# A change to a kernel

A Trainium2 kernel in raw Bass. Each change is traced through the code before it is run; then its result is given, and at the end why.

## The inputs

From the reference program:

~~~python
D_MODEL = 1024
BATCH = 1
SEQ = 256
DEPTH = 1
MIX_WIDTH = D_MODEL
CONV_CH = MIX_WIDTH // 2
RWKV_CH = MIX_WIDTH - CONV_CH
RWKV_HEAD = 64
RWKV_HEADS = RWKV_CH // RWKV_HEAD
CONV_WIDTH = 31
LORA_W = 64
LORA_A = 64
LORA_G = 128
RWKV_PROJ = 3 * RWKV_CH + LORA_W + LORA_A + LORA_G
IN_PROJ = 2 * CONV_CH + RWKV_PROJ
RWKV_SPLITS = [RWKV_CH, 2 * RWKV_CH, 3 * RWKV_CH, 3 * RWKV_CH + LORA_W, 3 * RWKV_CH + LORA_W + LORA_A]
PEER_HEADS = 8
PEER_NKEYS = 128
PEER_EXPERTS = PEER_NKEYS * PEER_NKEYS
PEER_DQ = 256
PEER_TOPK = 16
PEER_CHUNK = 128
RMS_EPS = 1e-6
LN_EPS = 1e-5
GN_EPS = 64e-5
F32 = jnp.float32
HEAD_DIM = 128
DSA_HEADS = 4
MOBA_HEADS = 4
IDX_HEADS = 8
IDX_DIM = 64
DSA_TOPK_MAX = 256
MOBA_BLOCK = 256
MOBA_TOPK = 3
D_FF = -(-8 * D_MODEL // 768) * 256
ROPE_THETA = 10000.0
EPS = 1e-6
NEG = -1e30
DSA_Q_BLOCK = 128
MOBA_Q_BLOCK = 32
DSA_W = DSA_HEADS * HEAD_DIM
MOBA_W = MOBA_HEADS * HEAD_DIM
IN_W = sum(IN_SIZES)
N_MOD = 6
def setup_inputs(seed=0):
    out = dict(first_inputs(seed))
    for name, value in second_inputs(seed + 1).items():
        if name != "x":
            out[name + "_2"] = value
    return out
def setup_inputs(seed=0):
    import zlib
    import numpy as np
    out = dict(_drawn_inputs(seed))
    spreads = {}
    factors = {'norm_mix_g': 4.509,
     'conv_dw_b': 5.268,
     'conv_ln_w': 6.759,
     'conv_ln_b': 6.914,
     'rwkv_w2': 2.905,
     'rwkv_a0': 4.147,
     'rwkv_k_k': 3.416,
     'rwkv_k_a': 3.591,
     'rwkv_gn_w': 7.424,
     'rwkv_gn_b': 7.369,
     'norm_ffn_g': 8.0,
     'g_mix_norm_2': 5.077,
     'g_ffn_norm_2': 4.07,
     'g_q_dsa_2': 8.0,
     'g_k_dsa_2': 8.0,
     'g_q_moba_2': 8.0,
     'g_k_moba_2': 8.0}
    for name, (base, spread) in spreads.items():
        noise = np.random.default_rng([zlib.crc32(name.encode()), seed]).standard_normal(out[name].shape)
        drawn = base * np.exp(spread * noise) if base else spread * noise
        out[name] = __import__('jax').numpy.asarray(drawn.astype(out[name].dtype))
    for name, factor in factors.items():
        out[name] = (out[name] * factor).astype(out[name].dtype)
    return out
~~~

## The kernel

This version passes the check below. Parts that the changes do not touch are left out, as marked.

~~~python
from contextlib import ExitStack
import numpy as np
import concourse.bass as bass
from concourse import mybir
ALU = mybir.AluOpType
ACT = mybir.ActivationFunctionType
F32 = mybir.dt.float32
U32 = mybir.dt.uint32
F32R = mybir.dt.float32r
AX_X = mybir.AxisListType.X
P = 128
D = 1024
KT = D // P
T = 256
TT = T // P
# ... lines 16 to 50 left out
SLOTS = {}
_n = 0
for _name, _w in [("ada", 4), ("w_in", 6), ("ada2", 2), ("lora", 1), ("ada3", 6), ("mod2", 12), ("w_out", 2),
                  ("w_q", 4),
                  ("w_in2", 10), ("rope", 1), ("gates", 2), ("w_br", 2), ("w_out2", 2), ("w_gu", 11), ("w_down", 8)]:
    SLOTS[_name] = (_n, _w)
# ... lines 57 to 96 left out
def build(nc, xT_in, vecs_in, consts_in, slots_in, experts_in, out):
    with ExitStack() as ctx:
# ... lines 99 to 102 left out
        psum = [ctx.enter_context(nc.psum_tensor(f"bank{i}", [P, 512], F32)) for i in range(8)]
# ... lines 104 to 106 left out
        uT = sb("uT", [P, KT, T])
# ... lines 108 to 123 left out
        def area(at, *shape, rounded=False):
            n = int(np.prod(shape))
            assert at + n <= ARENA, (at, shape)
            a = arena[:, at:at + n]
            if rounded:
                a = nc.alloc_sbuf_tensor_at(f"rounded{at}", [P, n], F32R, offset=arena_at + 4 * at)[:, :]
            if len(shape) == 1:
                return a
            names = "abcde"[:len(shape)]
            kw = {k: s for k, s in zip(names[1:], shape[1:])}
            return a.rearrange(f"p ({' '.join(names)}) -> p {' '.join(names)}", **kw)
# ... lines 135 to 142 left out
        def slot(n, width=512, kts=KT, rounded=False):
            return (ring_r if rounded else ring)[:, n % RING, 0:kts * width].rearrange("p (k n) -> p k n", k=kts)
        def wait_slot(eng, n):
            eng.wait_ge(slot_loaded[n % RING], 16 * (n // RING + 1))
# ... lines 147 to 153 left out
        def after(name, part=None):
            o, w = SLOTS[name]
# ... lines 156 to 172 left out
        GV = [(0, SLOTS[n][0] + i) for n in ("ada", "ada2", "ada3") for i in range(SLOTS[n][1])]
        GV += [(1, SLOTS["mod2"][0] + i) for i in range(12)]
# ... lines 175 to 179 left out
        def pe_mod_row(pe, q):
# ... lines 181 to 186 left out
            for k in range(KT):
                g = 32 * (k % 4)
                ins = pe.matmul(psum[row_bank(q)][g:g + 32, :], csil[:, which, k, :], slot(n)[:, k, :],
# ... lines 190 to 217 left out
        def act_squares(act, ready):
            for k in range(KT):
                ready(k)
                act.activation(uT[:, k, :], xT[:, k, :], ACT.Square).then_inc(nm_sq, 1)
        def pe_sum_squares(pe):
            for k in range(KT):
                pe.wait_ge(nm_sq, KT * norms[0] + k + 1)
                ins = pe.matmul(psum[0][:, 0:T], ones, uT[:, k, :], start=(k == 0), stop=(k == KT - 1))
            ins.then_inc(nm_ms, 1)
        class Norm:
# ... lines 228 to 235 left out
            def act(self, act, split, rooted=False):
                if not rooted:
                    self.act_rstd(act)
                split.act_hi(act, 0)
                for k in range(KT + 2):
                    if k < KT:
                        act.wait_ge(nm_n, KT * self.n + k + 1)
                        act.activation(uT[:, k, :], uT[:, k, :], ACT.Identity,
# ... lines 244 to 248 left out
                for i in range(1, LEAD):
                    split.act_hi(act, i)
            def dve(self, dve, split):
                dve.wait_ge(nm_rstd, 2 * self.n + 2)
                for k in range(KT):
                    dve.scalar_tensor_tensor(uT[:, k, :], xT[:, k, :], self.gains[:, k:k + 1], self.root,
                                             ALU.mult, ALU.mult).then_inc(nm_n, 1)
                    if k == 2:
                        split.dve_lo(dve, 0)
                split.dve_x(dve)
                for i in range(1, LEAD):
                    split.dve_lo(dve, i)
# ... lines 261 to 312 left out
        class Split:
            count = xcount = 0
            def __init__(self, pieces, kts, x, at, mm, buffers=6, x_split=None):
                self.base, self.xbase = Split.count, Split.xcount
                Split.count += len(pieces)
                Split.xcount += 0 if x_split else x.shape[1] // 2
# ... lines 319 to 321 left out
                if x_split:
                    self.xh, self.xl = x_split
                else:
                    n = x.shape[1]
                    self.xh = area(at, n, T, rounded=True)
                    self.xl = area(at + n * T, n, T, rounded=True)
            def weights(self, i, rounded=False):
                n, width, col, _ = self.pieces[i]
                return slot(n, width, self.kts, rounded)[:, :, col:col + P]
            def act_x_pair(self, act, k):
                act.copy(self.xh[:, k:k + 2], self.x[:, k:k + 2]).then_inc(split_xhi, 1)
# ... lines 333 to 335 left out
            def dve_x(self, dve):
                for k in range(0, self.x.shape[1], 2):
                    dve.wait_ge(split_xhi, self.xbase + k // 2 + 1)
                    dve.tensor_tensor(self.xl[:, k:k + 2], self.x[:, k:k + 2], self.xh[:, k:k + 2],
                                      ALU.subtract).then_inc(split_xlo, 1)
            def act_hi(self, act, i):
                if i < len(self.pieces):
                    wait_slot(act, self.pieces[i][0])
                    if i >= self.buffers:
                        act.wait_ge(self.mm, self.pieces[i - self.buffers][3] + 1)
                    act.copy(self.hi[:, i % self.buffers], self.weights(i)).then_inc(split_hi, 1)
            def dve_lo(self, dve, i):
                if i < len(self.pieces):
                    dve.wait_ge(split_hi, self.base + i + 1)
                    dve.tensor_tensor(self.weights(i, True), self.weights(i), self.hi[:, i % self.buffers],
                                      ALU.subtract).then_inc(split_lo, 1)
            def act_start(self, act):
                self.act_hi(act, 0)
                self.act_x(act)
                for i in range(1, LEAD):
                    self.act_hi(act, i)
            def dve_start(self, dve):
                self.dve_lo(dve, 0)
                self.dve_x(dve)
                for i in range(1, LEAD):
                    self.dve_lo(dve, i)
            def pe_products(self, pe, i, dst, first_x=0, wait_x=True):
                pe.wait_ge(split_lo, self.base + i + 1)
                hi, lo = self.hi[:, i % self.buffers], self.weights(i, True)
                for k in range(self.kts):
                    if wait_x and k % 2 == 0:
                        pe.wait_ge(split_xlo, self.xbase + (first_x + k) // 2 + 1)
                    xh, xl = self.xh[:, first_x + k, :], self.xl[:, first_x + k, :]
                    pe.matmul(dst, hi[:, k, :], xh, start=(k == 0), stop=False)
                    pe.matmul(dst, hi[:, k, :], xl, start=False, stop=False)
                    ins = pe.matmul(dst, lo[:, k, :], xh, start=False, stop=(k == self.kts - 1))
                return ins
# ... lines 373 to 379 left out
        win = Split([(SLOTS["w_in"][0] + s, 512, col, i) for i, (s, col) in enumerate(w_in_tiles[:SPLIT])],
                    KT, uT, 10496, in_mm)
        with nc.Block() as block:
# ... lines 383 to 390 left out
            def _(pe):
                for i, (s, col) in enumerate(w_in_tiles):
# ... lines 393 to 395 left out
                    if i < SPLIT:
                        ins = win.pe_products(pe, i, dst)
                    else:
                        n = SLOTS["w_in"][0] + s
                        if col == 0:
                            wait_slot(pe, n)
                        for k in range(KT):
                            ins = pe.matmul(dst, slot(n)[:, k, col:col + P], uT[:, k, :], start=(k == 0), stop=(k == KT - 1))
# ... lines 404 to 415 left out
            def _(act):
                s0 = SLOTS["w_in"][0]
                mix_norm.act(act, win, rooted=True)
                for i in range(22):
                    win.act_hi(act, i + LEAD)
# ... lines 421 to 440 left out
            def _(dve):
                v = chain("v", dve, seq_v)
                mix_norm.dve(dve, win)
                for i in range(LEAD, SPLIT):
                    win.dve_lo(dve, i)
# ... lines 446 to 484 left out
        T2, T3, T4 = uT[:, 0:4, :], uT[:, 4:8, :], mixT[:, 4:8, :]
# ... lines 486 to 490 left out
        rw = {x: sem("rw_" + x) for x in ("zero", "xs", "th", "sg", "lora", "sigw", "a", "g", "ld", "L", "D", "sq",
                                          "ss", "nrm", "kap", "bs", "ks", "rs", "rk", "bonus", "gout", "ssmax")}
        with nc.Block() as block:
# ... lines 494 to 508 left out
            def _(dve):
# ... lines 510 to 542 left out
                for ct in range(CT):
                    dve.tensor_tensor(RH[:, ct, :, 0, :], by_chunk(T4)[:, ct], dec[:, ct, :, 0:C], ALU.mult).then_inc(rw["kap"], 1)
                    dve.tensor_tensor(RH[:, ct, :, 1, :], by_chunk(r)[:, ct], dec[:, ct, :, 1:], ALU.mult).then_inc(rw["rs"], 1)
# ... lines 546 to 555 left out
            def _(act):
# ... lines 557 to 586 left out
                act.wait_ge(rw["rs"], CT)
# ... lines 588 to 596 left out
            def _(pe):
                n = SLOTS["lora"][0]
# ... lines 599 to 651 left out
        Ybd = uT[:, :, :].rearrange("p a (d x) -> p (a d) x", d=2).rearrange("p (c e) x -> p c e x", c=NC)
# ... lines 653 to 902 left out
        def residual_block(tag, name, tiles, rhs, gates, load, at, width=512, kts=KT, buffers=6, x_split=None,
                           squares=True):
            mm, ev = sem(tag + "_mm"), sem(tag + "_ev")
            s0 = SLOTS[name][0]
            sp3 = Split([(s0 + s, width, col, i) for i, (s, col) in enumerate(tiles)], kts, rhs, at, mm, buffers,
                        x_split)
            with nc.Block() as block:
# ... lines 910 to 913 left out
                def _(pe):
                    for i in range(len(tiles)):
                        sp3.pe_products(pe, i, psum[i][:, 0:T], wait_x=not x_split).then_inc(mm, 1)
# ... lines 917 to 919 left out
                def _(act):
                    sp3.act_hi(act, 0)
                    if not x_split:
                        sp3.act_x(act)
                    for i in range(1, LEAD):
                        sp3.act_hi(act, i)
                    for i in range(len(tiles)):
                        sp3.act_hi(act, i + LEAD)
                        if squares:
                            act.wait_ge(ev, i + 1)
                            act.activation(uT[:, i, :], xT[:, i, :], ACT.Square).then_inc(nm_sq, 1)
                @block.vector
                def _(dve):
                    sp3.dve_lo(dve, 0)
                    if not x_split:
                        sp3.dve_x(dve)
                    for i in range(1, LEAD):
                        sp3.dve_lo(dve, i)
                    for i, (s, _) in enumerate(tiles):
                        sp3.dve_lo(dve, i + LEAD)
                        dve.wait_ge(mm, i + 1)
                        dve.scalar_tensor_tensor(xT[:, i, :], psum[i][:, 0:T], gates[:, i:i + 1], xT[:, i, :],
# ... lines 942 to 964 left out
        temps = uT[:, :, :].rearrange("p a t -> p (a t)")
# ... lines 966 to 986 left out
        wq = Split([(SLOTS["w_q"][0] + i // 4, 512, (i % 4) * P, i) for i in range(NHP)], KT, uT, 2048, wq_mm,
                   buffers=4)
        def q_tile(i):
            return slot(SLOTS["w_q"][0] + i // 4)[:, 0:TT, (i % 4) * P:(i % 4 + 1) * P]
# ... lines 991 to 997 left out
        with nc.Block() as block:
            @block.sync
            def _(sp):
                sp.dma_start(mixT[:, :, :].rearrange("p a t -> p (a t)"), slots_in[KEYS_AT][:, 0:NHP * NKEYS]
                             ).then_inc(keys_loaded, 16)
                load_slots(sp, after("w_out"), SLOTS["w_in2"][0])
                last = NROW - 1
                sp.wait_ge(row_loaded[last % GRING], 16 * (last // GRING + 1))
                load_slots(sp, SLOTS["w_in2"][0], after("w_q"))
# ... lines 1007 to 1020 left out
            def _(pe):
                def piece(i):
                    if i >= 2:
                        pe.wait_ge(wq_ev, i - 1)
                    wq.pe_products(pe, i, psum[4 + i % 2][:, 0:T]).then_inc(wq_mm, 1)
# ... lines 1026 to 1044 left out
                def out_sums(tt):
                    for k in range(KT):
                        pe.wait_ge(px_sq, KT * tt + k + 1)
                        pe.matmul(psum[0][:, half_tile(tt)], ones, uT[:, k, half_tile(tt)],
# ... lines 1049 to 1053 left out
                for k in range(KT):
                    pe.wait_ge(nm_shift, shifted[0] + k + 1)
                    for tt in range(TT):
                        ins = pe.transpose(psum[2 * tt + k // 4][:, (k % 4) * P:(k % 4 + 1) * P],
                                           uT[:, k, half_tile(tt)], ident)
# ... lines 1059 to 1092 left out
            def _(act):
# ... lines 1094 to 1099 left out
                def squares(tt):
                    for k in range(KT):
                        act.wait_ge(px_out, KT * tt + k + 1)
                        act.activation(uT[:, k, half_tile(tt)], xT[:, k, half_tile(tt)], ACT.Square,
                                       scale=D ** -0.5).then_inc(px_sq, 1)
                ffn_norm.act(act, wq)
                wq.act_hi(act, 3)
# ... lines 1107 to 1112 left out
                wq.act_hi(act, 4)
                wq.act_hi(act, 5)
# ... lines 1115 to 1117 left out
                for h in range(HEADS):
                    for tt in range(TT):
                        for k in range(TOPK):
                            r, n = row_of(h, tt, k), tt * TOPK + k
                            if h < HEADS - 2:
                                if n == 7:
                                    q_out(2 * h + 4)
                                    wq.act_hi(act, 2 * h + 6)
                                if n == 15:
                                    q_out(2 * h + 5)
                                    wq.act_hi(act, 2 * h + 7)
# ... lines 1129 to 1148 left out
            def _(dve):
# ... lines 1150 to 1168 left out
                def key_step(h, s):
                    if s == 0:
                        dve.wait_ge(sc_mm, h + 1)
                        if h % 2:
                            dve.sem_inc(slot_used[(SLOTS["w_q"][0] + h // 2) % RING], 1)
# ... lines 1174 to 1202 left out
                def gates(h):
# ... lines 1204 to 1227 left out
                wq.dve_lo(dve, 3)
# ... lines 1229 to 1238 left out
                wq.dve_lo(dve, 4)
                wq.dve_lo(dve, 5)
                gates(0)
                before = None
                for h in range(HEADS):
                    for tt in range(TT):
                        for k in range(TOPK):
# ... lines 1246 to 1270 left out
                            if n == 18:
                                wq.dve_lo(dve, 2 * h + 6)
                            if n == 22:
                                wq.dve_lo(dve, 2 * h + 7)
                            if n == 24:
                                gates(h + 1)
# ... lines 1277 to 1303 left out
        items += [item("weight", 4, tt, wi[:, tt, :], scale=IDX_SCALE) for tt in range(TT)]
        items += [item("feat", 5, i * P, qk[:, 8 + i, :]) for i in range(4)]
        items += [item("feat", 6, i * P, qk[:, 12 + i, :]) for i in range(4)]
        items += [item("token", 7, tt, vtok[:, 1, tt, :]) for tt in range(TT)]
        items += [item("feat", 8 + i // 4, (i % 4) * P, sgate[:, i, :], ACT.Sigmoid) for i in range(8)]
        i2_mm, i2_ev = sem("i2_mm"), sem("i2_ev")
        i2_feat = [n for n, it in enumerate(items) if it[0] == "feat"]
        wi2 = Split([(SLOTS["w_in2"][0] + items[n][1], 512, items[n][2], n) for n in i2_feat], KT, uT, 11552, i2_mm)
        whi = area(21792, KT, CH, rounded=True)
        tok_hi, tok_lo = sem("tok_hi"), sem("tok_lo")
        TOKENS = (2, 7)
        def act_token(act, s, half):
            n, k = SLOTS["w_in2"][0] + s, slice(4 * half, 4 * half + 4)
            wait_slot(act, n)
            act.copy(whi[:, k, :], slot(n)[:, k, :]).then_inc(tok_hi, 1)
        def dve_token(dve, s, half):
            n, k = SLOTS["w_in2"][0] + s, slice(4 * half, 4 * half + 4)
            dve.wait_ge(tok_hi, 2 * TOKENS.index(s) + half + 1)
            dve.tensor_tensor(slot(n, rounded=True)[:, k, :], slot(n)[:, k, :], whi[:, k, :],
                              ALU.subtract).then_inc(tok_lo, 1)
        with nc.Block() as block:
            @block.sync
            def _(sp):
                load_slots(sp, after("w_q"), after("w_in2"))
            @block.tensor
            def _(pe):
                s0 = SLOTS["w_in2"][0]
                for n, (kind, s, col, *_) in enumerate(items):
                    if n == 0 or items[n - 1][1] != s:
                        wait_slot(pe, s0 + s)
                    if n >= 8:
                        pe.wait_ge(i2_ev, n - 7)
                    bank, w = psum[n % 8], slot(s0 + s)
                    if kind == "feat":
                        wi2.pe_products(pe, i2_feat.index(n), bank[:, 0:T]).then_inc(i2_mm, 1)
                        continue
                    cols = slice(col * P, (col + 1) * P)
                    for k in range(KT):
                        if kind == "weight":
                            ins = pe.matmul(bank[:, 0:HEADS], uT[:, k, cols], w[:, k, P:P + HEADS],
                                            start=(k == 0), stop=(k == KT - 1))
                            continue
                        if k % 4 == 0:
                            pe.wait_ge(tok_lo, 2 * TOKENS.index(s) + k // 4 + 1)
                        xh, xl = wi2.xh[:, k, cols], wi2.xl[:, k, cols]
                        pe.matmul(bank[:, :], xh, whi[:, k, :], start=(k == 0), stop=False)
                        pe.matmul(bank[:, :], xl, whi[:, k, :], start=False, stop=False)
                        ins = pe.matmul(bank[:, :], xh, slot(s0 + s, rounded=True)[:, k, :], start=False, stop=(k == KT - 1))
                    ins.then_inc(i2_mm, 1)
            @block.scalar
            def _(act):
                s0 = SLOTS["w_in2"][0]
                mix2_norm.act(act, wi2, rooted=True)
                for n, (kind, s, col, dst, func, scale) in enumerate(items):
                    if kind == "feat":
                        wi2.act_hi(act, i2_feat.index(n) + LEAD)
                    act.wait_ge(i2_mm, n + 1)
                    if n == len(items) - 1 or items[n + 1][1] != s:
                        act.sem_inc(slot_used[(s0 + s) % RING], 1)
                    width = {"feat": T, "token": CH, "weight": HEADS}[kind]
                    act.activation(dst, psum[n % 8][:, 0:width], func, scale=scale).then_inc(i2_ev, 1)
                    if n in (1, 3):
                        act_token(act, 2, n // 2)
                    if n in (19, 21):
                        act_token(act, 7, (n - 19) // 2)
            @block.vector
            def _(dve):
                mix2_norm.dve(dve, wi2)
                for k in range(KT):
                    dve.scalar_tensor_tensor(xT[:, k, :], xT[:, k, :], vcol("final_g", k), roots[:, 0, :],
                                             ALU.mult, ALU.mult)
                for i in range(LEAD, len(i2_feat)):
                    wi2.dve_lo(dve, i)
                    if i in (4, 6):
                        dve_token(dve, 2, i // 6)
                    if i in (18, 20):
                        dve_token(dve, 7, i // 20)
        if STOP == "w_in2":
            return
        rope = slot(SLOTS["rope"][0], P, 32).rearrange("p k n -> p (k n)")
# ... lines 1384 to 1403 stand in the diff
                if n % 4 == 3:
                    act.sem_inc(slot_used[(SLOTS["gates"][0] + n // 4) % RING], 1)
                act.activation(sgate[:, 8 + n, :], psum[4 + n % 4][:, 0:T], ACT.Sigmoid).then_inc(gt_ev, 1)
        with nc.Block() as block:
            @block.tensor
            def _(pe):
                wait_slot(pe, SLOTS["rope"][0])
                for g in range(GROUPS):
                    bank = psum[g % 4]
                    if 4 <= g < 7:
                        pe.wait_ge(hr["iev"], g - 3)
                    elif 7 <= g < 15:
                        pe.wait_ge(hr["sev"], g - 6)
                    elif g >= 15:
                        pe.wait_ge(hr["rev"], g - 14)
                    if g >= 11:
                        pe.wait_ge(hr["nrm"], 2 * (g - 11) + 2)
                    if 3 <= g < 11:
                        pe.wait_ge(hr["sq"], (g - 3) // 2 + 1)
                    for j in range(2):
                        if g < 3:
                            if 2 * g + j == 5:
                                continue
                            l, r = rot[1], qki[:, 2 * g + j, :]
                        elif g < 11:
                            l, r = ones, rs[:, 2 * (g - 3) + j, :]
                        else:
# ... lines 1431 to 1442 stand in the diff
                                   ACT.Ln, bias=epsc[:, 0:1], scale=1.0 / HD).then_inc(hr["sev"], 1)
                for i in range(8):
# ... lines 1445 to 1451 stand in the diff
                v = chain("v", dve, seq_v)
                def rotate(g, x, n, which, base):
                    dve.wait_ge(hr["mm"], g + 1)
                    t = ro[:, g % 4, 0:n, :]
                    s = [P, n, T]
                    ps = psum[g % 4][:, 0:n * T].rearrange("p (j t) -> p j t", j=n)
                    v(dve.tensor_tensor(t, ps, sin[which].unsqueeze(1).to_broadcast(s), ALU.mult))
                    dve.sem_inc(hr[base], 1)
                    v(dve.tensor_tensor(x, x, cos[which].unsqueeze(1).to_broadcast(s), ALU.mult))
                    dve.tensor_tensor(x, x, t, ALU.add).then_inc(hr["fin"], 1)
# ... lines 1462 to 1481 stand in the diff
            @block.tensor
            def _(pe):
                for n in range(TT * HEADS):
                    tt, h = n // HEADS, n % HEADS
                    s = slice(64 * (h % 2), 64 * (h % 2) + 64)
                    if n >= 4:
                        pe.wait_ge(ix_relu, n - 3)
                    pe.matmul(psum[n % 4][:, 0:width[tt]], qki[s, h // 2, tt * P:(tt + 1) * P],
                              qki[s, 4, 0:width[tt]], start=True, stop=True).then_inc(ix_mm, 1)
                for n in range(4, 8):
                    pe_gate(pe, n)
            @block.scalar
            def _(act):
                for n in range(TT * HEADS):
                    tt = n // HEADS
                    act.wait_ge(ix_mm, n + 1)
                    if n >= 4:
                        act.wait_ge(ix_acc, n - 3)
                    act.activation(relu[:, n % 4, 0:width[tt]], psum[n % 4][:, 0:width[tt]],
                                   ACT.Relu).then_inc(ix_relu, 1)
                act_gates(act, 4, 8)
            @block.vector
            def _(dve):
                for n in range(TT * HEADS):
                    tt, h = n // HEADS, n % HEADS
                    dve.wait_ge(ix_relu, n + 1)
                    if h:
                        dve.wait_ge(ix_acc, n)
                    dst = score[:, tt, 0:width[tt]]
                    prev = causal[:, tt, 0:width[tt]] if h == 0 else dst
                    dve.scalar_tensor_tensor(dst, relu[:, n % 4, 0:width[tt]], wi[:, tt, h:h + 1], prev,
                                             ALU.mult, ALU.add).then_inc(ix_acc, 1)
                dve.wait_ge(ix_acc, TT * HEADS)
                count = 0
                for r in range(DSA_TOPK // 8):
                    for op in range(2):
                        for tt in range(TT):
                            src = score if r == 0 else left
                            if r or op:
                                dve.wait_ge(ix_top, count - TT + 1)
                            if op == 0:
                                ins = dve.max(max8[:, tt, :], src[:, tt, 0:width[tt]])
                            else:
                                ins = dve.match_replace(left[:, tt, 0:width[tt]], max8[:, tt, :],
                                                        src[:, tt, 0:width[tt]], TAKEN)
                            ins.then_inc(ix_top, 1)
                            count += 1
                v = chain("v", dve, seq_v)
                dve.wait_ge(ix_top, count)
                for tt in range(TT):
                    w = slice(0, width[tt])
                    v(dve.tensor_scalar(maskd[:, tt, w], left[:, tt, w], TAKEN / 2, NEG, ALU.is_gt, ALU.mult))
                    v(dve.tensor_tensor(maskd[:, tt, w], maskd[:, tt, w], causal[:, tt, w], ALU.add))
        if STOP == "idx":
            return
        NI = 16
        sm = area(18224, 4, T)
        pT = area(19248, 2, T)
        nmax, psm, rsm = area(19760, NI), area(19776, NI), area(19792, NI)
        at = {x: sem("at_" + x) for x in ("s", "sm", "max", "exp", "rec", "p", "t", "pT", "o", "oT")}
        def what(n):
            b, h, tt = n // 8, n // 2 % 4, n % 2
            return b, h, tt, width[tt]
        with nc.Block() as block:
            @block.sync
            def _(sp):
                load_slots(sp, after("w_in2"), after("gates"))
            @block.tensor
            def _(pe):
                def scores(n):
                    b, h, tt, w = what(n)
                    if n >= 4:
                        pe.wait_ge(at["sm"], n - 3)
                    pe.matmul(psum[n % 4][:, 0:w], qk[:, 8 * b + h, tt * P:(tt + 1) * P], qk[:, 8 * b + 4 + h, 0:w],
                              start=True, stop=True).then_inc(at["s"], 1)
                def flips(n):
                    b, h, tt, w = what(n)
                    pe.wait_ge(at["p"], n + 1)
                    if n >= 2:
                        pe.wait_ge(at["pT"], n - 1)
# ... lines 1562 to 1582 left out
            def _(dve):
                for n in range(NI + 1):
                    if n < NI:
# ... lines 1586 to 1589 left out
                        mask = (causal if b else maskd)[:, tt, 0:w]
# ... lines 1591 to 1602 left out
                dve.sem_inc(slot_used[SLOTS["rope"][0] % RING], 1)
# ... lines 1604 to 1626 left out
        wbr = Split([(SLOTS["w_br"][0] + n // 8, D, (n % 8) * P, n) for n in range(16)], 4, mixT, 19840, br_mm)
        with nc.Block() as block:
            @block.sync
            def _(sp):
                load_slots(sp, after("gates"), after("w_br"))
            @block.tensor
            def _(pe):
                for n in range(16):
                    if n >= 8:
                        pe.wait_ge(br_ev, n - 7)
                    wbr.pe_products(pe, n, psum[n % 8][:, 0:T], 4 * (n // 8)).then_inc(br_mm, 1)
            @block.scalar
            def _(act):
                wbr.act_start(act)
                for n in range(LEAD, 16):
                    wbr.act_hi(act, n)
            @block.vector
            def _(dve):
                s0 = SLOTS["w_br"][0]
                wbr.dve_start(dve)
                for n in range(16):
                    b, m = n // 8, n % 8
                    wbr.dve_lo(dve, n + LEAD)
# ... lines 1650 to 1665 left out
        NGU = SLOTS["w_gu"][1]
        wgu = Split([(SLOTS["w_gu"][0] + n // 4, 512, (n % 4) * P, n) for n in range(4 * NGU)], KT, uT, 5632, gu_mm)
        ffh, ffl = area(15872, FT, T, rounded=True), area(21504, FT, T, rounded=True)
        ff_hi = sem("ff_hi")
        with nc.Block() as block:
# ... lines 1671 to 1674 left out
            def _(pe):
                for n in range(4 * NGU):
# ... lines 1677 to 1682 left out
                    wgu.pe_products(pe, n, psum[n % 8][:, 0:T]).then_inc(gu_mm, 1)
            @block.scalar
            def _(act):
                ffn2_norm.act(act, wgu)
                for m in range(4 * NGU):
                    s, j = m // 4, m % 4
                    wgu.act_hi(act, m + LEAD)
# ... lines 1690 to 1700 left out
            def _(dve):
                ffn2_norm.dve(dve, wgu)
                for m in range(4 * NGU):
                    s, j = m // 4, m % 4
                    wgu.dve_lo(dve, m + LEAD)
                    if j >= 2:
# ... lines 1707 to 1710 left out
                        if j == 3:
                            dve.sem_inc(slot_used[(SLOTS["w_gu"][0] + s) % RING], 1)
# ... lines 1713 to 1719 left out
        residual_block("dn", "w_down", [(i, 0) for i in range(8)], ff, mod2[:, 40:48],
                       (after("w_gu"), NSLOTS), 0, width=P, kts=FT, buffers=4, x_split=(ffh, ffl), squares=False)
# ... lines 1722 to 1728 left out
def kernel(**inputs):
# ... lines 1730 to 1739 left out
    def fill(name, a, width=512):
        s0, n = SLOTS[name]
# ... lines 1742 to 1748 left out
    tiles(SLOTS["w_in"][0] + 5, np.concatenate([wi, np.zeros((D, 256), np.float32)], axis=1))
    s = SLOTS["lora"][0]
# ... lines 1751 to 1758 left out
    s = SLOTS["w_in2"][0]
# ... lines 1760 to 1765 left out
    fill("gates", wi[:, 2120 + 5 * 512:])
    consts, rope = shape_constants()
    slots[SLOTS["rope"][0]] = rope
    tiles(SLOTS["w_br"][0], w["w_br_dsa_2"][0])
    tiles(SLOTS["w_br"][0] + 1, w["w_br_moba_2"][0])
    fill("w_out2", w["w_out_2"][0])
    gu = w["w_gate_up_2"][0]
    for j in range(11):
        tiles(SLOTS["w_gu"][0] + j, np.concatenate([gu[:, j * 256:(j + 1) * 256],
# ... lines 1775 to 1787 left out
~~~

## The check

Each version is built for the chip and then run in the instruction-level simulator with its race detector on. The run must end, and the outputs must be finite and agree with the reference within bounds. A version can fail by a data race, a semaphore race, a deadlock, NaN or inf, wrong values, a read of memory that it has not written, or a refusal by the build. The simulator fills memory that was never written with NaN and refuses most reads of bytes that still belong to an earlier tile.

## Change 1, to the kernel above

~~~diff
--- before.py
+++ after.py
@@ -1384,20 +1384,18 @@
         cos, sin = (rope[:, 0:T], rope[:, 512:512 + T]), (rope[:, T:512], rope[:, 512 + T:1024])
         causal = rope[:, 1024:1536].rearrange("p (t s) -> p t s", t=TT)
         rot = (rope[:, 1536:1664], rope[:, 1664:1792])
-        rs = area(11552, 16, T)
-        ro = area(15648, 4, 2, T)
+        rs = area(21792, 16, T)
+        ro = area(25888, 4, 2, T)
         GROUPS = 19
         hr = {x: sem("hr_" + x) for x in ("sq", "mm", "iev", "sev", "rec", "nrm", "cs", "rev", "fin")}
         gains2 = ("g_q_dsa_2", "g_k_dsa_2", "g_q_moba_2", "g_k_moba_2")
         gt_mm, gt_ev = sem("gt_mm"), sem("gt_ev")
+        wgt = Split([(SLOTS["gates"][0] + n // 4, 512, (n % 4) * P, n) for n in range(8)], KT, uT, 11552, gt_mm,
+                    x_split=(wi2.xh, wi2.xl))
         def pe_gate(pe, n):
-            wait_slot(pe, SLOTS["gates"][0] + n // 4)
             if n >= 4:
                 pe.wait_ge(gt_ev, n - 3)
-            for k in range(KT):
-                ins = pe.matmul(psum[4 + n % 4][:, 0:T], slot(SLOTS["gates"][0] + n // 4)[:, k, (n % 4) * P:(n % 4 + 1) * P],
-                                uT[:, k, :], start=(k == 0), stop=(k == KT - 1))
-            ins.then_inc(gt_mm, 1)
+            wgt.pe_products(pe, n, psum[4 + n % 4][:, 0:T], wait_x=False).then_inc(gt_mm, 1)
         def act_gates(act, first, last):
             for n in range(first, last):
                 act.wait_ge(gt_mm, n + 1)
@@ -1431,12 +1429,14 @@
                             l, r = rot[0], qk[:, 2 * (g - 11) + j, :]
                         ins = pe.matmul(bank[:, j * T:(j + 1) * T], l, r, start=True, stop=True)
                     ins.then_inc(hr["mm"], 1)
-                    if g in (2, 10, 12, 14):
-                        pe_gate(pe, (2, 10, 12, 14).index(g))
+                    if g in (6, 12, 14, 16):
+                        pe_gate(pe, (6, 12, 14, 16).index(g))
             @block.scalar
             def _(act):
                 for i in range(4):
                     act.activation(rs[:, 4 * i:4 * i + 4, :], qk[:, 4 * i:4 * i + 4, :], ACT.Square).then_inc(hr["sq"], 1)
+                    if i in (1, 3):
+                        wgt.act_hi(act, i // 2)
                 for g in range(3, 11):
                     act.wait_ge(hr["mm"], g + 1)
                     act.activation(rs[:, 2 * g - 6:2 * g - 4, :], psum[g % 4][:, :].rearrange("p (j t) -> p j t", j=2),
@@ -1445,7 +1445,13 @@
                     act.wait_ge(hr["sev"], i + 1)
                     act.activation(rs[:, 2 * i:2 * i + 2, :], rs[:, 2 * i:2 * i + 2, :], ACT.Exp,
                                    scale=-0.5).then_inc(hr["rec"], 1)
-                act_gates(act, 0, 4)
+                for n in range(2, 6):
+                    wgt.act_hi(act, n)
+                act_gates(act, 0, 1)
+                wgt.act_hi(act, 6)
+                act_gates(act, 1, 2)
+                wgt.act_hi(act, 7)
+                act_gates(act, 2, 4)
             @block.vector
             def _(dve):
                 wait_slot(dve, SLOTS["rope"][0])
@@ -1462,20 +1468,26 @@
                 for g in range(3):
                     n = 1 if g == 2 else 2
                     rotate(g, qki[:, 2 * g:2 * g + n, :], n, 1, "iev")
+                    if g:
+                        wgt.dve_lo(dve, g - 1)
                 for i in range(8):
                     dve.wait_ge(hr["rec"], i + 1)
                     for j in (2 * i, 2 * i + 1):
                         dve.scalar_tensor_tensor(qk[:, j, :], qk[:, j, :], vcol(gains2[j // 4]), rs[:, j, :],
                                                  ALU.mult, ALU.mult).then_inc(hr["nrm"], 1)
                 for i in range(8):
+                    if i % 2 == 0:
+                        wgt.dve_lo(dve, 2 + i // 2)
                     rotate(11 + i, qk[:, 2 * i:2 * i + 2, :], 2, 0, "rev")
+                wgt.dve_lo(dve, 6)
+                wgt.dve_lo(dve, 7)
         if STOP == "rope":
             return
-        relu = area(0 + 15648, 4, T)
-        score = area(16672, TT, T)
-        left = area(17184, TT, T)
-        max8 = area(17696, TT, 8)
-        maskd = area(17712, TT, T)
+        relu = area(18720, 4, T)
+        score = area(19744, TT, T)
+        left = area(20256, TT, T)
+        max8 = area(20768, TT, 8)
+        maskd = area(20784, TT, T)
         ix_mm, ix_relu, ix_acc, ix_top = sem("ix_mm"), sem("ix_relu"), sem("ix_acc"), sem("ix_top")
         width = [P * (tt + 1) for tt in range(TT)]
         with nc.Block() as block:
~~~

### Trace

**Step 1, the hunks in order.**
- Hunk 1: `rs` moves from 11552 to 21792 and `ro` from 15648 to 25888. A new `wgt = Split(..., KT, uT, 11552, gt_mm, x_split=(wi2.xh, wi2.xl))` has 8 pieces. `pe_gate` loses its `wait_slot` and plain product and gains `wgt.pe_products`, on banks 4 to 7.
- Hunk 2: gates 0 to 3 are issued after g = 6, 12, 14, 16, no longer 2, 10, 12, 14.
- Hunks 2 and 3, scalar queue: `wgt.act_hi` 0 and 1 among the squares, 2 to 5 after the Exp loop, 6 and 7 between gate evacuations.
- Hunk 4, vector queue: `wgt.dve_lo` 0 and 1 in the first rotations, 2 to 5 in the last rotations, then 6 and 7.
- Hunk 4, index arrays: `relu` to 18720, `score` 19744, `left` 20256, `max8` 20768, `maskd` 20784.

**Step 2, where Split places its parts.** The line that makes `self.hi` is left out (319 to 321), but it stands before `if x_split`. The sizes are known. Each of `xh` and `xl` takes 8*256 = 2048 words. `hi` takes 6 buffers of 8*128 = 1024, so 6144. The total from 11552 is 10240 and ends at 21792, where `whi` begins.

Two layouts suggest themselves: hi first (hi 11552–17696, `xh` 17696–19744, `xl` 19744–21792), or x first (`xh` 11552, `xl` 13600, hi 15648–21792). The `dn` call has `at` 0, x_split, and `ffh` at 15872. Its hi takes 4*22*128 = 11264 words. Placed after a skipped x of 2*22*256 = 11264 words it would run to 22528, over `ffh`; so with x_split hi starts at `at`. Hi first, with `at` advanced afterwards, fits this simply. The exact line is unseen, so both readings are carried on.

**Step 3, the new rs and ro.** `rs` has 16*256 = 4096 words, 21792–25888, exactly the old `whi`. `ro` has 2048, 25888–27936. `whi` was last read by the token products in the previous `nc.Block`. No printed line of the rope block reads `whi`. The largest printed area end elsewhere is `ffl`, 21504 + 5632 = 27136; ARENA is not printed, so the bound at 27936 cannot be formed. It stays a small open risk.

**Step 4, does the removed `wait_slot` leave the gate weights unguarded?** `act_hi` begins with `wait_slot(act, self.pieces[i][0])`, copies and raises split_hi. `dve_lo` waits `split_hi >= base + i + 1`, rewrites the slot in place and raises split_lo. `pe_products` waits `split_lo >= base + i + 1`. The load is therefore covered through the chain. Slot release stays in `act_gates` at n % 4 == 3, after `gt_mm` reached n + 1, so the lo reads have ended. Closed.

**Step 5, can the three queues stall?**
- Scalar: `act_hi` 0 and 1 need only the slot. PE at g = 3 needs sq 1, reached.
- Vector: `dve_lo(0)` after g = 1 and `dve_lo(1)` after g = 2 need split_hi base + 1 and + 2, given during the squares.
- PE gate 0 after g = 6 needs lo 1, and g = 6 needs iev 3, which rotate 2 gives. Gate 1 after g = 12 needs lo 2.
- Scalar then issues `act_hi` 2 to 5 with no mm wait (i < 6), so hi reaches 6. Vector at i = 0 does lo 2, i = 2 lo 3, i = 4 lo 4, i = 6 lo 5.
- Gate 2 after g = 14 needs lo 3, set at i = 0. g = 16 needs rev 2 from i = 1; gate 3 after it needs lo 4, set at i = 2, whose rotate needs only mm 14.
- `act_hi(6)` waits gt_mm 1 and `act_hi(7)` waits gt_mm 2; gates 0 and 1 give those. Final `dve_lo` 6 and 7 follow.

No cycle appears. Split.count order matches: wgt is made after `wi2` and before `wbr`, and increments on each queue follow that order. `pe_gate` for n >= 4 waits gt_ev n − 3, so banks 4 to 7 are reused after evacuation, while g uses banks 0 to 3.

Under hi first, wgt.hi lies over the dead wi2.hi at 11552–17696, and 17696–21792 is untouched, since the new `rs` and `ro` lie from 21792 up. Gates 0 to 3 read whole operands. With `wait_x=False` the x waits are skipped, yet the x halves were completed in the previous block, whose products waited for them. Under a variant with x first and hi at 11552, hi would instead overwrite `xh` at once, a fault already here.

**Step 7, are they still intact in the index block?** That block's PE code ends with `for n in range(4, 8): pe_gate(pe, n)`, so gates 4 to 7 still read all k of `xh` and `xl`. New `relu` is 18720–19744: (18720 − 17696)/256 = 4, so `relu[:, 0]` to `relu[:, 3]` are `xh[:, 4]` to `xh[:, 7]`. `score` 19744–20256 is `xl[:, 0:2]`, `left` is `xl[:, 2:4]`, and `maskd` with `max8` reaches 21296, inside `xl[:, 4:7]`.

First trip: scalar n = 0 waits ix_mm 1 and writes words 18720–18847 (width 128), part of `xh[:, 4]`, long before PE gate 4. Middle trip: n = 8 (tt = 1, width 256) replaces `xh[:, 4]` wholly. Last trip: PE matmul n = 15 waits `ix_relu >= 12`, then gate 4 waits gt_ev 1 and split_lo, both met in the rope block.

Scalar's n = 15 waits ix_mm 16 and writes `relu[:, 3]` = `xh[:, 7]`, while PE gate 4 goes on to read `xh[:, 7]`. Relu 12 to 14 are likewise only bounded by ix_mm and ix_acc. The PE has no wait on ix_relu above 12. Vector writes `score` and then `left` with no semaphore tied to the gates. The skill's overview page says engines run in parallel and are ordered only by semaphores, so these are unordered write/read pairs.

**Step 8, does the other layout rescue it?** With x first and hi always at 15648, buffer 4 is 19744–20768 and buffer 5 is 20768–21792. Gates 4 and 5 read hi buffers 4 and 5, where `score`, `left` and `maskd` are written by vector without order. It fails there too. The address choice conflicts in every reading.

**Step 9, the later users.** `maskd` 20784–21296 is read in attention, whose `sm`, `pT`, `nmax`, `psm`, `rsm` end at 19808. No overlap. Values of `relu` and `score` are rewritten per trip, so the index result is not itself disturbed; only the gates' operands are.

**Step 10, forecast.** The overlap of `relu`, `score` and `left` with operands still read by gates 4 to 7 is certain and nothing orders the accesses. The race detector should report it before the wrong sgate values could reach the output comparison. Wrong values rank second, an ARENA refusal third.

Verdict before the run: it fails with a data race (chance of passing: 5 in 100).

### Result

The version read memory that it had not written, or went out of bounds.

~~~text
RuntimeError: Attempt to read data for sbuf tensor rounded19744_8673 (id: 33) accessed memory that's potentially conflicting with
  - arena (line 100, 
~~~

## Trying a fix

Step 7 found it: `rounded19744` is `wi2.xl`, and `score` starts on that word through `arena` (the message is cut after line 100). All five index arrays need space outside 11552–21792; `rs`, 21792–25888, is dead once the rope block ends.

~~~diff
--- before.py
+++ after.py
@@ -1484,9 +1484,9 @@
         if STOP == "rope":
             return
-        relu = area(18720, 4, T)
-        score = area(19744, TT, T)
-        left = area(20256, TT, T)
-        max8 = area(20768, TT, 8)
-        maskd = area(20784, TT, T)
+        relu = area(21792, 4, T)
+        score = area(22816, TT, T)
+        left = area(23328, TT, T)
+        max8 = area(23840, TT, 8)
+        maskd = area(23856, TT, T)
         ix_mm, ix_relu, ix_acc, ix_top = sem("ix_mm"), sem("ix_relu"), sem("ix_acc"), sem("ix_top")
         width = [P * (tt + 1) for tt in range(TT)]
~~~

The five arrays now fill 21792 to 24368, inside the finished `rs` and clear of the gate buffers and both x halves. The bound already admitted `ro` up to 27936. `maskd` must last through attention; its printed arrays end at 19808, and `wbr` reaches this range only afterwards. The risk is an array in a left-out attention line, or a fault in the gate order that the refused read hid. Both look small. Chance of passing: 88 in 100.

The patched version passed the check.

The run confirms the move: all five arrays and the x halves now have separate space, and no fault shows in the gate order or the left-out attention lines that the forecast feared (not run on a chip). It cures the fault with no added wait and keeps every part of the change except the five addresses, giving up no overlap of work. The try said that all five arrays need space outside 11552–21792, which is a little too strict. Gates 4 to 7 use `hi` buffers 4, 5, 0 and 1, so buffers 2 and 3, at 13600 to 15648, are free in the index block, but their 2048 words cannot hold the 2576 words of all five arrays.

## Why change 1 failed

The check decides the case: it refuses a read of bytes that another tensor now holds. Before the change, `pe_gate` read `uT`, and the index arrays began at 15648, so the x halves were already dead when they were overwritten. On a chip, by the code, gates 4 to 7 would multiply overwritten x halves and give wrong values (not run).

The trace in hindsight. Step 7 found the overlap but ended with "these are unordered write/read pairs". It noted that the first relu write comes "long before PE gate 4", but then reasoned from relu 12 to 15, said of vector's `score` writes that they have "no semaphore tied to the gates", which is false of the first eight, and took a missing late wait to mean no order at all. The printed waits order the early writes: `pe.wait_ge(ix_relu, n - 3)` at n = 15 and `act.wait_ge(ix_acc, n - 3)` at n = 11 put the first eight score writes before gate 4. That is a certain overwrite, met at gate 4's second product, and the check lists reading another tensor's bytes as its own failure. Only the later writes, such as those of `left`, are unordered; the patched version has neither kind.

Step 8 made the same error for its other layout with "written by vector without order": there too the first eight `score` writes would come before gate 4, over words of `hi` buffer 4. Step 10 repeated the error with "nothing orders the accesses" and so chose the race. It also kept an ARENA refusal as a risk, but this run got past the build. The layout left open in steps 2 and 8 is settled by the message: `xl` at 19744 means `hi` comes first.

To carry over. When a change keeps operands alive into a later block, list every area placed over them there, and follow the wait chain to the first late read: a write ordered before it is a certain overwrite, not a race.
